# A change to a kernel

A Trainium2 kernel in raw Bass. Each change is traced through the code before it is run; then its result is given, and at the end why.

## The inputs

From the reference program:

~~~python
D_MODEL = 1024
BATCH = 1
SEQ = 512
DEPTH = 1
DEC_BATCH = 8
DEC_SEQ = 4
PAST_LEN = 4096
PAGE_SIZE = 128
SC_DIM = D_MODEL
SC_CONV_W = 3
SSD_EXPAND = 2
SSD_INNER = SSD_EXPAND * D_MODEL
SSD_HEADDIM = 64
SSD_HEADS = SSD_INNER // SSD_HEADDIM
SSD_GROUPS = 4
SSD_STATE = 128
SSD_CONV_W = 4
SSD_CONV_DIM = SSD_INNER + 2 * SSD_GROUPS * SSD_STATE
SSD_CHUNK = 128
MEM_LEN = 256
MEM_HEADS = 4
MEM_HEAD_DIM = D_MODEL // MEM_HEADS
MEM_DIM = MEM_HEADS * MEM_HEAD_DIM
N_BRANCHES = 3
IN_SIZES = (SC_DIM, SC_DIM, SC_DIM, SSD_INNER, SSD_CONV_DIM, SSD_HEADS, MEM_DIM, N_BRANCHES * D_MODEL)
IN_PROJ_DIM = 3 * SC_DIM + SSD_INNER + SSD_CONV_DIM + SSD_HEADS + MEM_DIM + N_BRANCHES * D_MODEL
N_EXP_GROUPS = 4
EXP_PER_GROUP = 8
N_EXPERTS = N_EXP_GROUPS * EXP_PER_GROUP
EXP_TOPK = 2
EXP_FF = 512
MOE_BLOCK = 128
ALPHA = (2 * DEPTH) ** 0.25
BETA = (8 * DEPTH) ** -0.25
LN_EPS = 1e-5
RMS_EPS = 1e-6
kernel_name = "hybrid_sconv_ssd_memxattn_hiermoe_deepnorm_step"
~~~

The reference program's inputs, by name, type and shape:

~~~text
x_prompt: float32 [1, 512, 1024]
x_sample: float32 [8, 4, 1024]
mem_prompt: float32 [1, 256, 1024]
cache_mem_k: float32 [1, 8, 256, 4, 256]
cache_mem_v: float32 [1, 8, 256, 4, 256]
state_sconv: float32 [1, 8, 2, 1024]
state_ssd_conv: float32 [1, 8, 3, 3072]
state_ssd: float32 [1, 8, 32, 64, 128]
w_in: float32 [1, 1024, 12320]
w_sconv: float32 [1, 3, 1024]
w_sconv_out: float32 [1, 1024, 1024]
w_ssd_conv: float32 [1, 4, 3072]
b_ssd_conv: float32 [1, 3072]
ssd_dt_bias: float32 [1, 32]
ssd_a_log: float32 [1, 32]
ssd_d: float32 [1, 32]
ssd_norm_w: float32 [1, 2048]
w_ssd_out: float32 [1, 2048, 1024]
w_mem_k: float32 [1, 1024, 1024]
w_mem_v: float32 [1, 1024, 1024]
w_mem_out: float32 [1, 1024, 1024]
w_o: float32 [1, 1024, 1024]
ln1_g: float32 [1, 1024]
ln1_b: float32 [1, 1024]
w_router_grp: float32 [1, 1024, 4]
b_router_grp: float32 [1, 4]
w_router_exp: float32 [1, 1024, 32]
b_router_exp: float32 [1, 32]
w_exp_in: float32 [1, 32, 1024, 1024]
w_exp_out: float32 [1, 32, 512, 1024]
ln2_g: float32 [1, 1024]
ln2_b: float32 [1, 1024]
~~~

## The kernel

This version passes the check below. Parts that the changes do not touch are left out, as marked.

~~~python
from contextlib import ExitStack, contextmanager
import concourse.bass as bass
from concourse import mybir
F32 = mybir.dt.float32
F32R = mybir.dt.float32r
I32 = mybir.dt.int32
U32 = mybir.dt.uint32
ALU = mybir.AluOpType
ACT = mybir.ActivationFunctionType
AX = mybir.AxisListType
ds = bass.ds
P = 128
D = 1024
KT = D // P
SEQ, NSEQ, LS = 512, 8, 4
SAMP = NSEQ * LS
T = SEQ + SAMP
HT = T // 2
TT = -(-T // P)
TPAD = TT * P
INNER, HEADS, HD, GROUPS, NS = 2048, 32, 64, 4, 128
HG = HEADS // GROUPS
GT = HG * HD // P
XT = INNER // P
CT = XT + 2 * GROUPS
CHUNKS = SEQ // P
MEM, MH, MHD = 256, 4, 256
NG, EPG, NE, FF = 4, 8, 32, 512
ALPHA = 2.0 ** 0.25
LN_EPS, RMS_EPS = 1e-5, 1e-6
SLAB = 1024
RING = 4
TMP = 576
UP3, UP4 = SEQ + 2 + NSEQ * (LS + 2), SEQ + 3 + NSEQ * (LS + 3)
N_X, N_S, N_Z, N_B, N_A, N_KV, N_M, N_O = 24, 32, 16, 24, 16, 16, 16, 8
DENSE = N_X + N_S + N_Z + N_B + N_A + N_KV + N_M + N_O
STEPS = GROUPS * CHUNKS
# ... lines 38 to 41 left out
ESLAB = 12
ERAW, ESPL = 12, 4
NB = NE + 1
OV0 = DENSE + NB * ESLAB
# ... lines 46 to 53 stand in the diff
    def done(self, ins):
        ins.then_inc(self.sem, 1)
        self.n += 1
        return ins
    def sync(self):
        self.eng.wait_ge(self.sem, self.n + self.shift)
    @contextmanager
    def loop(self, times, steps):
        start = self.n
        with self.eng.Fori(0, times) as i:
            self.shift = i * steps
            yield i
        assert self.n - start == steps, (self.n - start, steps)
        self.shift, self.n = 0, start + times * steps
def build(nc, A):
    with ExitStack() as ctx:
        at = [nc.sbuf_base + 31 & ~31]
        def place(name, shape, dt=F32, base=None):
            size = 4
            for s in shape[1:]:
                size *= s
            size = size + 31 & ~31
            where = at[0] if base is None else base
            if base is None:
                at[0] += size
            assert where + size <= nc.sbuf_usable_end, (name, where + size - nc.sbuf_usable_end)
            return nc.alloc_sbuf_tensor_at(name, shape, dt, offset=where)
# ... lines 81 to 84 left out
        def sem(name):
            return ctx.enter_context(nc.semaphore(name))
        ps = ctx.enter_context(nc.psum_tensor("ps", [P, 8, 512], F32))
        cst = place("cst", [P, CW])
# ... lines 89 to 91 left out
        acs_tok = place("acs_tok", [P, TT, HEADS])
        dte_tok = place("dte_tok", [P, TT, HEADS])
        dec = place("dec", [P, CHUNKS, HEADS])
        decs = place("decs", [P, NSEQ, HEADS])
        small = place("small", [P, 48])
# ... lines 97 to 99 left out
        normw = place("normw", [P, XT])
# ... lines 101 to 104 left out
        xh = place("xh", [P, KT, T], F32R, r_x)
        xl = place("xl", [P, KT, T], F32R, r_x + KT * T * 4)
        tmp_at = at[0]
        tmp = place("tmp", [P, RING, TMP])
# ... lines 109 to 111 left out
        r_m = region(KT * T * 4)
        merged = place("merged", [P, KT, T], F32, r_m)
        hT = place("hT", [P, 2, HG * HD], F32, r_m)
        bc = place("bc", [P, 2, HG, P], F32, r_m + 8192)
        r_v = at[0]
# ... lines 117 to 125 stand in the diff
        cvnew = place("cvnew", [P, CT, NSEQ + 1, 3], F32, t0 + 2304)
        xraw = place("xraw", [P, KT, TPAD], F32, r_m)
        wdt = place("wdt", [P, KT, HEADS], F32, t0 + 4896)
# ... lines 129 to 132 left out
        s0 = t0
        Ef = place("Ef", [P, 2, GT, P], F32, s0)
        xdt = place("xdt", [P, HG * HD], F32, s0 + 4096)
        xdtd = place("xdtd", [P, HG * HD], F32, s0 + 6144)
        btok = place("btok", [P, NS], F32, s0 + 8192)
# ... lines 138 to 163 stand in the diff
        mv = place("mv", [P, 2, D], F32, r_t)
        mmh = place("mmh", [P, KT, MEM], F32R, r_t + 8192)
        mml = place("mml", [P, KT, MEM], F32R, r_t + 16384)
# ... lines 167 to 223 left out
        x_in = [sem(f"x_in{i}") for i in range(4)]
        raw_in = [sem(f"raw_in{i}") for i in range(RING)]
        w_hi = sem("w_hi")
        w_lo = sem("w_lo")
        w_free = sem("w_free")
        evac = sem("evac")
        tmp_free = sem("tmp_free")
        dve_c, pool_c = sem("dve_c"), sem("pool_c")
        x_hi, x_lo = sem("x_hi"), sem("x_lo")
        dt_mm, dt_v, dt_a, acs_st = sem("dt_mm"), sem("dt_v"), sem("dt_a"), sem("acs_st")
        pads, silu_done = sem("pads"), sem("silu_done")
        bc_in, ef_in = [sem(f"bc_in{i}") for i in range(2)], [sem(f"ef_in{i}") for i in range(2)]
        pe_a, pe_b, seg, mexp, mready, xdtd_ready, grp_done = (
# ... lines 237 to 248 stand in the diff
                 "g_in0 g_in1 sc_out0 sc_out1 cur cur_ov fin_in0 fin_in1 gate_v gd_a f_mm f_v f_a f_sd f_p f_st ov_p on").split()
        Z = {n_: sem("z_" + n_) for n_ in names}
        eraw_in = [sem(f"eraw_in{i}") for i in range(ERAW)]
        S0, U0, n, u = {}, {}, 0, 0
        for name, slabs, units in (("X", N_X, 24), ("S", N_S, 32), ("Z", N_Z, 16), ("B", N_B, 16), ("A", N_A, 16),
                                   ("KV", N_KV, 0), ("M", N_M, 16), ("O", N_O, 0)):
            S0[name], U0[name] = n, u
            n, u = n + slabs, u + units
# ... lines 257 to 262 stand in the diff
            return 16 * (b // RING + 1) if i is None else i * (16 * k // RING) + 16 * (b // RING + 1)
        def prompt_sample(flat, pad):
            w = LS + pad
# ... lines 266 to 270 left out
        def _(sp_):
            def load(b, i=None, k=0):
                sp_.wait_ge(w_lo, ix(b + 1, i, k))
                src = A["slabs"][b] if i is None else A["slabs"][ds(ix(b, i, k), 1)].rearrange("o p n -> p (o n)")
                sp_.dma_start(raw[:, b % RING], src).then_inc(raw_in[b % RING], 16)
# ... lines 276 to 290 left out
            sp_.dma_start(cst[:], A["cst"]).then_inc(in_sem["cst"], 16)
            sp_.dma_start(wsc[:], A["wsc"]).then_inc(in_sem["conv"], 16)
            sp_.dma_start(sprev[:], A["sprev"]).then_inc(in_sem["conv"], 16)
            sp_.dma_start(normw[:], A["normw"]).then_inc(in_sem["norm"], 16)
# ... lines 295 to 312 left out
            def load_ef(it):
                g, c = divmod(it, CHUNKS)
                e = g * (CHUNKS - 1) + c - 1
                cols = A["acs"][HG * g:HG * g + HG, c * P:c * P + P].rearrange("(t two) l -> two t l", two=2)
                for half in range(2):
                    sp_.dma_start(Ef[HD * half:HD * half + HD, e % 2], cols[half].partition_broadcast(HD)).then_inc(ef_in[e % 2], 16)
            def spill(j):
# ... lines 320 to 328 left out
            for it in range(STEPS):
                b = S0["S"] + 2 * it
                if it + 2 < STEPS:
                    sp_.wait_ge(mexp, it + 1)
# ... lines 333 to 339 left out
                if it + 2 < STEPS and (it + 2) % CHUNKS:
                    sp_.wait_ge(grp_done, it + 1)
                    load_ef(it + 2)
                load(b + RING + 1)
# ... lines 344 to 372 stand in the diff
            sp_.dma_start(al[:].bitcast(F32), A["ald"].rearrange("k p t -> p k t")).then_inc(Z["a_in"], 16)
            sp_.dma_start(memraw[:], A["memT"]).then_inc(Z["mem_in"], 16)
            stream(S0["A"] + RING, N_A + N_KV, 4)
            sp_.wait_ge(Z["kv_a"], 1)
            sp_.dma_start(A["mk"].rearrange("(m p) d -> p m d", p=P), mk[:]).then_inc(stored, 16)
            sp_.wait_ge(Z["kv_a"], 2)
# ... lines 379 to 384 left out
            sp_.wait_ge(w_free, RING + S0["O"])
# ... lines 386 to 435 left out
            def rows(ap, t):
# ... lines 437 to 451 left out
        def _(pe):
            pe.sem_inc(w_free, RING)
            def slab_unit(b, ub, sh, sl, i=None, k=0, ku=0, first=True, last=True, koff=0):
                pe.wait_ge(w_lo, ix(b + RING + 1, i, k))
                if first:
                    pe.wait_ge(evac, ix(ub + 1, i, ku))
                s = b % RING
                for kk in range(KT):
                    col = slice(kk * P, kk * P + P)
                    for m, (w, x) in enumerate(((wh, sh), (wh, sl), (wl, sh))):
                        for half in range(2):
                            r = nc.tensor.matmul(ps[:, 2 * (ub % 2) + half, 0:HT], w[:, s, col],
                                                 x[:, koff + kk, half * HT:half * HT + HT],
                                                 start=first and kk == 0 and m == 0,
                                                 stop=last and kk == KT - 1 and m == 2)
                r.then_inc(w_free, 1)
# ... lines 468 to 488 left out
            pe.wait_ge(in_sem["cst"], 16)
# ... lines 490 to 513 left out
            for it in range(STEPS):
                g, c = divmod(it, CHUNKS)
                b, u, at_ = S0["S"] + 2 * it, U0["S"] + 2 * it, slice(c * P, c * P + P)
# ... lines 517 to 529 left out
                pe.wait_ge(mready, it + 1)
                pe.wait_ge(btok_ready, it + 1)
                for h in range(HG):
                    nc.tensor.matmul(ps[HD * (h % 2):HD * (h % 2) + HD, 6, (h // 2) * P:(h // 2) * P + P],
                                     xdt[:, h * HD:h * HD + HD], Mt[:, it % 2, h], start=True, stop=True)
# ... lines 535 to 588 stand in the diff
                        pe.wait_ge(Z["a_in"], 32)
                    src = (ah, al) if m >= 2 else (xh, xl)
                    slab_unit(S0["A"] + m, U0["A"] + m, *src, i, 4, 4)
            pe.wait_ge(evac, 2 + U0["M"])
            pe.wait_ge(Z["mem_lo"], 1)
            for what in range(2):
                if what:
                    pe.wait_ge(Z["kv_a"], 1)
# ... lines 597 to 817 left out
        def _(act):
            act.sem_inc(evac, 2)
            def split(b, i=None, k=0):
                act.wait_ge(raw_in[b % RING], fills(b, i, k))
                act.wait_ge(w_free, ix(b + 1, i, k))
                nc.scalar.activation(wh[:, b % RING], raw[:, b % RING], ACT.Copy).then_inc(w_hi, 1)
            def pair(ub):
                return ps[:, 2 * (ub % 2):2 * (ub % 2) + 2, 0:HT]
            def take(b, ub, i=None, k=0, ku=0):
                act.wait_ge(w_free, ix(b + RING + 1, i, k))
                act.wait_ge(tmp_free, ix(ub + 1, i, ku))
            def evacuate(b, ub, func, i=None, k=0, ku=0):
                take(b, ub, i, k, ku)
                nc.scalar.activation(tmp[:, ub % RING, 0:T].rearrange("p (h t) -> p h t", h=2), pair(ub), func).then_inc(evac, 1)
# ... lines 832 to 839 left out
            def conv_in(m, dst, first, i=None):
# ... lines 841 to 848 left out
                row = cv[:, m % 2]
# ... lines 850 to 875 left out
            def decays(it):
# ... lines 877 to 884 left out
                for h in range(HG):
                    r = nc.scalar.activation(Mt[:, it % 2, h], bc[:, it % 2, h], ACT.Relu, scale=-1.0,
                                             bias=acs_tok[:, c, g * HG + h:g * HG + h + 1])
# ... lines 888 to 912 left out
            for it in range(STEPS):
                b, k, r = S0["S"] + 2 * it, it // 4, 2 * (it % 4)
                act.wait_ge(pe_a, it + 1)
                nc.scalar.activation(btok[:], ps[:, 6, 0:P], ACT.Copy).then_inc(btok_ready, 1)
# ... lines 917 to 925 left out
                evacuate_s(r + 1, k)
                if it % 4 == 1:
# ... lines 928 to 965 stand in the diff
                split(b + 2)
                if m == 7:
                    act.wait_ge(Z["mem_in"], 16)
                    nc.scalar.activation(mmh[:], memraw[:], ACT.Copy).then_inc(Z["mem_hi"], 1)
            for what in range(2):
                for kk in range(KT):
                    split(S0["KV"] + KT * what + kk + 2)
                act.wait_ge(w_free, RING + S0["KV"] + KT * (what + 1))
                if what:
                    act.wait_ge(Z["mem_lo"], 1)
                for m in range(2):
                    r = nc.scalar.activation((mk, mv)[what][:, m].rearrange("p (h n) -> p h n", h=2), ps[:, 2 * m:2 * m + 2, :], ACT.Copy)
                r.then_inc(Z["kv_a"], 1)
# ... lines 979 to 982 left out
            def softmax(it):
# ... lines 984 to 986 left out
                nc.scalar.activation(prob[:, it % 2], ps[:, 4 + it % 2, 0:MEM], ACT.Exp, bias=stat[:, 1, it:it + 1],
                                     scale=MHD ** -0.5, accum_out=stat[:, 2, it:it + 1]).then_inc(Z["sm_exp"], 1)
# ... lines 989 to 1096 left out
            last = DENSE + KT + ESLAB * (NE - 1)
# ... lines 1098 to 1126 left out
        def _(pool):
            pool.wait_ge(in_sem["conv"], 64)
            with pool.Fori(0, CT // 4) as i:
                for m in range(4):
# ... lines 1131 to 1134 left out
                    pool.wait_ge(tmp_free, ix(m + 1, i, 4))
                    nc.gpsimd.tensor_copy(seqs[:, :, 0:3], cvprev[:, tile].rearrange("p o b l -> p (o b) l"))
                    nc.gpsimd.memset(slot[:, 0:3], 0.0).then_inc(pads, 1)
                    pool.wait_ge(evac, ix(m + 3, i, 4))
# ... lines 1139 to 1173 stand in the diff
            p_.sync()
            pool.dma_start(A["vtab"].rearrange("(b s) o -> b (s o)", s=P), vinit[:]).then_inc(Z["tab_st"], 16)
            pool.wait_ge(w_free, RING + DENSE)
# ... lines 1177 to 1197 left out
                pool.sem_inc(Z["on"], 1)
# ... lines 1199 to 1207 left out
                pool.sem_inc(Z["on"], 1)
# ... lines 1209 to 1232 left out
                    pool.sem_inc(Z["on"], 1)
# ... lines 1234 to 1240 left out
                    pool.sem_inc(Z["on"], 1)
# ... lines 1242 to 1250 left out
        def _(dve):
# ... lines 1252 to 1256 left out
            def low(b, i=None, k=0):
                dve.wait_ge(w_hi, ix(b + 1, i, k))
                s = b % RING
                v.tensor_tensor(wl[:, s], raw[:, s], wh[:, s].bitcast(F32), ALU.subtract).then_inc(w_lo, 1)
# ... lines 1261 to 1273 left out
                dve.wait_ge(in_sem["cst"], 16)
# ... lines 1275 to 1338 left out
            def conv_a(j):
# ... lines 1340 to 1345 left out
                row, w_ = vrow[:, 0:n_], lambda k: wsc[:, j, k:k + 1]
# ... lines 1347 to 1359 left out
            def product_a(j):
                ub = triple(j)[2]
                t_, w = tmp[:, ub % RING], LS + 2
# ... lines 1363 to 1373 left out
            for it in range(STEPS):
                g, c = divmod(it, CHUNKS)
                s, b, k, at_ = it % 2, S0["S"] + 2 * it, it // 4, slice(c * P, c * P + P)
                of8 = lambda t_: t_[:, c, g * HG:g * HG + HG].unsqueeze(2).to_broadcast([P, HG, HD])
# ... lines 1378 to 1392 left out
                tiles, h3 = xs[:, g * GT:g * GT + GT, at_], as8(hT[:, g % 2])
                intra = ps[:, 6, :].rearrange("p (j t) -> p j t", j=GT)
                if c:
# ... lines 1396 to 1404 left out
                    v.tensor_tensor(h3, h3, as8(ps[:, 4, :]), ALU.add).then_inc(grp_done, 1)
                else:
# ... lines 1407 to 1411 left out
                    v.tensor_copy(h3, as8(ps[:, 4, :])).then_inc(grp_done, 1)
                low(b + 3)
                if it % 4 == 1:
                    product_a(2 * k)
                if it % 4 == 2:
                    conv_a(2 * k + 1)
# ... lines 1418 to 1496 stand in the diff
                if m % 4 >= 2:
                    dve.wait_ge(evac, u + 3)
                    g_, y_ = tmp[:, m % 4 - 2, 0:T], tmp[:, m % 4, 0:T]
# ... lines 1500 to 1503 left out
                if m % 4 == 3:
                    c_.sync()
                    dve.sem_inc(tmp_free, 4)
                if m == 8:
                    dve.wait_ge(Z["mem_hi"], 1)
                    v.tensor_tensor(mml[:], memraw[:], mmh[:].bitcast(F32), ALU.subtract).then_inc(Z["mem_lo"], 1)
# ... lines 1510 to 1512 left out
            v.tensor_copy(mkT[:].rearrange("p (a f) m -> p a (f m)", a=4), ps[:, 4:8, :]).then_inc(Z["mkT_v"], 1)
# ... lines 1514 to 1564 left out
            for t in range(TT):
                n = min(P, T - t * P)
                row = x1[0:n, t, 0:512]
# ... lines 1568 to 1687 left out
            def h_low(n_, i=None, k=0):
                dve.wait_ge(Z["hT_hi"], ix(n_ + 1, i, k))
                v.tensor_tensor(hTl[:].rearrange("p k q -> p (k q)"), ps[:, 4, :], hTh[:].rearrange("p k q -> p (k q)").bitcast(F32),
                                ALU.subtract).then_inc(Z["hT_lo"], 1)
            def y_out(n_, s, bend, i=None, k=0, kb=0, fill=None):
                dve.wait_ge(w_free, ix(RING + bend + 1, i, kb))
                if fill is not None or n_ >= 2:
                    dve.wait_ge(Z[f"sc_out{s}"], fill if fill is not None else ix(16 * (n_ // 2), i, 16))
                v.tensor_copy(yb[:, s, 512:1024], ps[:, 6, :]).then_inc(Z["y_ev1"], 1)
            for b in range(3):
# ... lines 1698 to 1704 stand in the diff
                elow(DENSE + b)
            hidden(0)
# ... lines 1707 to 1724 left out
            last = DENSE + KT + ESLAB * (NE - 1)
# ... lines 1726 to 1769 left out
def kernel(**inputs):
# ... lines 1771 to 1773 left out
    I = {k: np.asarray(v)[0] if np.asarray(v).ndim and k not in ("x_prompt", "x_sample", "mem_prompt") else np.asarray(v)
# ... lines 1775 to 1778 left out
    def cols(w):
        return w.reshape(w.shape[0] // P, P, *w.shape[1:]).transpose(1, 0, *range(2, w.ndim + 1))
    w = I["w_in"]
    o_b, o_c, o_x, o_z = 0, D, 2 * D, 3 * D
# ... lines 1783 to 1785 left out
    o_g = o_q + D
    def pick(a, m):
        return tiles(w[:, a:a + m])
    def mix(*lists):
        return [t for group in zip(*lists) for t in group]
    b_in = [tiles(I["w_ssd_out"][h * D:(h + 1) * D]) for h in range(2)]
# ... lines 1792 to 1794 left out
    scanned, gated = [], []
    for k in range(0, KT, 2):
# ... lines 1797 to 1803 stand in the diff
    x = np.concatenate([I["x_prompt"].reshape(SEQ, D), I["x_sample"].reshape(SAMP, D), np.zeros((TPAD - T, D), np.float32)])
    conv = lambda a: np.concatenate([a[..., INNER:], a[..., :INNER]], -1)
    tri = np.triu(np.ones((P, P), np.float32))
    same = np.kron(np.eye(NSEQ, dtype=np.float32), np.ones((LS, LS), np.float32))
    cst = np.zeros((P, CW), np.float32)
    cst[:, C_ID:C_ID + P] = np.eye(P)
    cst[:, C_TRI:C_TRI + P] = tri
# ... lines 1811 to 1816 stand in the diff
    cst[:, C_IOTA:C_IOTA + NE] = NE - np.arange(NE)
    cst[:, C_E128:C_E128 + NE] = P * np.arange(NE)
# ... lines 1819 to 1840 left out
    A, arrays = {}, {}
    for name, a in ins.items():
        arrays["in_" + name] = np.ascontiguousarray(a)
        A[name] = nc.dram_tensor("in_" + name, a.shape, mybir.dt.from_np(a.dtype), kind="ExternalInput").ap()
    for name, shape in SHAPES.items():
        A[name] = nc.dram_tensor("out_" + name, shape, F32, kind="ExternalOutput").ap()
    A["acs"] = nc.dram_tensor("acs_dram", (HEADS, T), F32).ap()
# ... lines 1848 to 1865 left out
~~~

## The check

Each version is built for the chip and then run in the instruction-level simulator with its race detector on. The run must end, and the outputs must be finite and agree with the reference within bounds. A version can fail by a data race, a semaphore race, a deadlock, NaN or inf, wrong values, a read of memory that it has not written, or a refusal by the build. The simulator fills memory that was never written with NaN and refuses most reads of bytes that still belong to an earlier tile. The race detector takes semaphore waits and drains, with what follows from them, as order. Queue order serves between TensorE's matmuls and transposes, except in the row-tile case below; on another engine it does not order a compute instruction's write after an earlier compute instruction's read, whatever the distance. It also counts as data races, when nothing orders them, two engines on one PSUM bank and 32-partition quadrant, reads included; two matmuls from different row tiles of one tiling mode into one bank and quadrant; and two Pool instructions in which different Q7 cores both read or both write the same 16 partitions, the cores being counted from each operand's start partition. A wait on an engine's compute instruction covers its earlier compute instructions. Most reads of SBUF or PSUM bytes last written under another tensor's name are refused, padding included.

## Change 1, to the kernel above

~~~diff
--- before.py
+++ after.py
@@ -46,8 +46,8 @@
 SKIP = 1 << 20
 C_ID, C_TRI, C_STRI, C_SUF, C_ONE = 0, 128, 256, 384, 512
 C_STRIS, C_SUFS, C_BM, C_IOTA, C_E128, C_TOK, C_G = 640, 672, 704, 712, 744, 776, 786
-C_OB, C_VAL = 790, 798
-CW = 800
+C_OB, C_VAL, C_MEAN = 790, 798, 800
+CW = 928
 class Count:
     def __init__(self, eng, sem):
         self.eng, self.sem, self.n, self.shift = eng, sem, 0, 0
@@ -117,9 +117,9 @@
         at[0] += KT * T * 4
         r_hi = region(XT * T * 4)
         xs = place("xs", [P, XT, T], F32, r_hi)
-        yh = place("yh", [P, XT, T], F32R, r_hi)
+        yl = place("yl", [P, XT, T], F32R, r_hi)
         r_t = at[0]
-        yl = place("yl", [P, XT, T], F32R, r_t)
+        yh = place("yh", [P, XT, T], F32R, r_t)
         BC = place("BC", [P, 2 * GROUPS, T], F32, r_t)
         t0 = r_t + 2 * GROUPS * T * 4
         cvprev = place("cvprev", [P, CT, NSEQ, 3], F32, t0)
@@ -138,26 +138,24 @@
         cbm = place("cbm", [P, P], F32, s0 + 8704)
         Mt = place("Mt", [P, 2, HG, P], F32, s0 + 9216)
         yt = place("yt", [P, GT, P], F32, s0 + 17408)
-        stg_s = place("stg_s", [P, GT + 1, SAMP], F32, s0)
-        M_s = place("M_s", [SAMP, HG, SAMP], F32, s0 + 1280)
-        bc_s = place("bc_s", [SAMP, HEADS, SAMP], F32, s0 + 3328)
-        xdt_s = place("xdt_s", [SAMP, HG * HD], F32, s0 + 7424)
-        E_s = place("E_s", [P, XT, SAMP], F32, s0 + 9472)
-        cbm_s = place("cbm_s", [SAMP, SAMP], F32, s0 + 11520)
-        xdtd_s = place("xdtd_s", [SAMP, GROUPS, HG * HD], F32, s0 + 11776)
-        btok_s = place("btok_s", [SAMP, GROUPS * NS], F32, s0 + 19968)
-        btok_m = place("btok_m", [SAMP, 2, GROUPS * NS], F32, s0)
-        ysb = place("ysb", [P, XT, SAMP], F32, s0 + 4096)
-        scr = place("scr", [P, XT, SAMP], F32, s0 + 7424)
+        ssum = place("ssum", [P, GROUPS, T], F32, r_t)
+        xdtd_s = place("xdtd_s", [SAMP, GROUPS, HG * HD], F32, r_t + 4 * GROUPS * T)
+        M_s = place("M_s", [SAMP, HEADS, SAMP], F32, s0)
+        E_s = place("E_s", [P, XT, SAMP], F32, s0 + 4096)
+        xdt_s = place("xdt_s", [SAMP, HG * HD], F32, s0 + 6144)
+        btok_s = place("btok_s", [SAMP, GROUPS * NS], F32, s0 + 8192)
+        btok_m = place("btok_m", [SAMP, 2, GROUPS * NS], F32, s0 + 10240)
+        cbm_s = place("cbm_s", [SAMP, SAMP], F32, s0 + 14336)
+        BCs = place("BCs", [P, 2 * GROUPS, SAMP], F32, s0 + 14464)
+        zs = place("zs", [P, XT, SAMP], F32, s0 + 15488)
+        ysb = place("ysb", [P, XT, SAMP], F32, s0 + 17536)
         hs = [place(f"hs{i}", [P, HEADS * HD], F32, r_m + 8192 * i) for i in range(2)]
         at[0] = s0 + 20480
         up = place("up", [P, UP3])
+        scr = place("scr", [P, XT, SAMP], F32, s0 + 20480)
         vrow = place("vrow", [P, UP3], F32, r_m + 4096)
         cv = place("cv", [P, 2, TMP], F32, r_v + 3072)
-        sq = place("sq", [P, GT, T], F32, r_m)
-        yn = place("yn", [P, 2, T], F32, r_m + 4 * GT * T)
-        ssum = place("ssum", [P, T], F32, r_m + 4 * (GT + 2) * T)
-        rst = place("rst", [P, T], F32, r_m + 4 * (GT + 3) * T)
+        rst = place("rst", [P, GROUPS, T], F32, tmp_at)
         ah = place("ah", [P, KT, T], F32R, r_hi)
         al = place("al", [P, KT, T], F32R, r_hi + 4 * KT * T)
         memraw = place("memraw", [P, KT, MEM], F32, r_t)
@@ -237,12 +235,12 @@
             sem("pe_a"), sem("pe_b"), sem("seg"), sem("mexp"), sem("mready"), sem("xdtd_ready"), sem("grp_done"))
         btok_ready = sem("btok_ready")
         stored = sem("stored")
-        sm_in, sa, sb_, sst_in, sst_pe, sst_mul, sst_add, sst_out = (
-            sem("sm_in"), sem("sa"), sem("sb_"), [sem("sst_in0"), sem("sst_in1")], sem("sst_pe"), sem("sst_mul"),
+        sm_in, sa, sb_, sst_in, sst_pe, sst_add, sst_out = (
+            sem("sm_in"), sem("sa"), sem("sb_"), [sem("sst_in0"), sem("sst_in1")], sem("sst_pe"),
             sem("sst_add"), [sem("sst_out0"), sem("sst_out1")])
         dt_v1, sst_y, sm_btok = sem("dt_v1"), sem("sst_y"), sem("sm_btok")
-        s_stg, s_grp, s_e = sem("s_stg"), sem("s_grp"), sem("s_e")
-        names = ("sq_done ss_done rms_mm rms_a yn_ready yh_done yl_done prod ah_done al_done spill a_in mem_in mem_hi mem_lo kv_a mkT_mm mkT_v "
+        s_free, s_bc = sem("s_free"), sem("s_bc")
+        names = ("z_prod sq_done ss_done rms_mm rst_ln rst_done yn_ready yh_done yl_done prod ah_done al_done spill a_in mem_in mem_hi mem_lo kv_a mkT_mm mkT_v "
                  "kv_st kvb_in0 kvb_in1 sc_mm sm_neg sm_exp sm_p pt_mm pt_a o_mm o_hi o_lo s_sT kvb_used "
                  "mg_t mg_a mg_v xt_in ln_in o_bank o_tile xpre ln_sd ln_mul ln_add x1_st tr_mm tr_a lg_mm r1_v r1_a r2_v rank_mm nov_v "
                  "nov_mm slot_v tab_st scat vload gi_v xT_mm xg_hi xg_lo sil h_v hT_mm hT_hi hT_lo y_ev0 y_ev1 "
@@ -257,6 +255,7 @@
         ident = cst[:, C_ID:C_ID + P]
         tri = cst[:, C_TRI:C_TRI + P]
         ones = cst[:, C_ONE:C_ONE + P]
+        mean = cst[:, C_MEAN:C_MEAN + P]
         def ix(b, i=None, k=0):
             return b if i is None else i * k + b
         def fills(b, i=None, k=0):
@@ -344,29 +343,33 @@
             spill(KT - 1)
             store_h(GROUPS - 1)
             cols = A["acs"][:, SEQ:T]
-            sp_.dma_start(bc_s[:], cols.partition_broadcast(SAMP)).then_inc(sm_in, 16)
+            sp_.dma_start(M_s[:], cols.partition_broadcast(SAMP)).then_inc(sm_in, 16)
             for half in range(2):
                 sp_.dma_start(E_s[HD * half:HD * half + HD],
                               cols.rearrange("(t two) l -> two t l", two=2)[half].partition_broadcast(HD)
                               ).then_inc(sm_in, 16)
             sp_.dma_start(A["snew"], snew[:]).then_inc(stored, 16)
             sp_.wait_ge(stored, 96)
-            for b in range(NSEQ):
+            def load_h(b):
                 if b >= 2:
                     sp_.wait_ge(sst_out[b % 2], 16 * (b // 2))
                 sp_.dma_start(hs[b % 2][:], A["h0"][b]).then_inc(sst_in[b % 2], 16)
-                if b >= 1:
-                    sp_.wait_ge(sst_add, b)
-                    sp_.dma_start(A["h_sample"][b - 1], hs[(b - 1) % 2][:]).then_inc(sst_out[(b - 1) % 2], 16)
-            sp_.wait_ge(sst_add, NSEQ)
-            sp_.dma_start(A["h_sample"][NSEQ - 1], hs[(NSEQ - 1) % 2][:]).then_inc(sst_out[(NSEQ - 1) % 2], 16)
-            for b in range(2):
-                sp_.wait_ge(sst_out[b], 16 * NSEQ // 2)
+            def store_hs(b):
+                sp_.wait_ge(sst_add, GROUPS * (b + 1))
+                sp_.dma_start(A["h_sample"][b], hs[b % 2][:]).then_inc(sst_out[b % 2], 16)
+            load_h(0)
+            load_h(1)
+            for z in range(N_Z):
+                load(S0["Z"] + RING + z)
+                if 6 <= z < 6 + NSEQ:
+                    store_hs(z - 6)
+                if 7 <= z < 5 + NSEQ:
+                    load_h(z - 5)
             def stream(first, count, k):
                 with sp_.Fori(0, count // k) as i:
                     for m in range(k):
                         load(first + m, i, k)
-            stream(S0["Z"] + RING, N_Z + N_B, 4)
+            stream(S0["B"] + RING, N_B, 4)
             sp_.wait_ge(Z["spill"], 32 * KT)
             sp_.wait_ge(w_free, RING + S0["A"])
             sp_.dma_start(ah[:].bitcast(F32), A["ahd"].rearrange("k p t -> p k t")).then_inc(Z["a_in"], 16)
@@ -535,54 +538,71 @@
                 pe.wait_ge(xdtd_ready, it + 1)
                 nc.tensor.matmul(ps[:, 4, :], btok[:], xdtd[:], start=True, stop=True).then_inc(pe_b, 1)
                 slab_unit(b + 1, u + 1, xh, xl)
-            for g in range(GROUPS):
-                pe.wait_ge(s_stg, g + 1)
-                if g == 0:
-                    pe.wait_ge(grp_done, STEPS)
-                else:
-                    pe.wait_ge(mready, CHUNKS * GROUPS + g)
-                    pe.wait_ge(btok_ready, CHUNKS * GROUPS + g)
+            def sample_in(g):
+                if g:
+                    pe.wait_ge(s_free, g)
                 for j in range(GT):
-                    nc.tensor.transpose(ps[0:SAMP, 4, j * P:j * P + P], stg_s[:, j], ident)
-                nc.tensor.transpose(ps[0:SAMP, 5, 0:P], stg_s[:, GT], ident)
-                nc.tensor.matmul(ps[0:SAMP, 5, P:P + SAMP], stg_s[:, GT], BC[:, GROUPS + g, SEQ:T], start=True, stop=True
-                                 ).then_inc(sa, 1)
-                pe.wait_ge(mready, CHUNKS * GROUPS + g + 1)
+                    nc.tensor.transpose(ps[0:SAMP, 4, j * P:j * P + P], xs[:, g * GT + j, SEQ:T], ident)
+                nc.tensor.transpose(ps[0:SAMP, 5, 0:P], BCs[:, g], ident)
+                nc.tensor.matmul(ps[0:SAMP, 5, P:P + SAMP], BCs[:, g], BCs[:, GROUPS + g], start=True, stop=True).then_inc(sa, 1)
+            def sample_out(g):
+                pe.wait_ge(mready, STEPS + g + 1)
                 for h in range(HG):
                     col = (g * GT + h // 2) * SAMP
                     r = nc.tensor.matmul(ps[HD * (h % 2):HD * (h % 2) + HD, 6, col:col + SAMP],
-                                         xdt_s[:, h * HD:h * HD + HD], M_s[:, h], start=True, stop=True)
+                                         xdt_s[:, h * HD:h * HD + HD], M_s[:, g * HG + h], start=True, stop=True)
                 r.then_inc(sb_, 1)
-            pe.wait_ge(xdtd_ready, CHUNKS * GROUPS + GROUPS)
-            pe.wait_ge(evac, 2 + U0["Z"])
-            for b in range(NSEQ):
+            def state_y(b):
                 pe.wait_ge(sst_in[b % 2], 16 * (b // 2 + 1))
                 for j in range(XT):
                     r = nc.tensor.matmul(ps[:, 7, j * SAMP + LS * b:j * SAMP + LS * b + LS], hs[b % 2][:, j * P:j * P + P],
-                                     BC[:, GROUPS + j // GT, SEQ + LS * b:SEQ + LS * b + LS], start=True, stop=True)
+                                         BCs[:, GROUPS + j // GT, LS * b:LS * b + LS], start=True, stop=True)
                 r.then_inc(sst_y, 1)
+            def state_add(b, g):
+                n_ = GROUPS * b + g
                 pe.wait_ge(sm_btok, b + 1)
-                if b:
-                    pe.wait_ge(sst_add, b)
-                for g in range(GROUPS):
-                    r = nc.tensor.matmul(ps[:, g, :], btok_m[:, b % 2, g * NS:g * NS + NS], xdtd_s[:, g], start=True, stop=True)
-                r.then_inc(sst_pe, 1)
-            pe.wait_ge(sst_add, NSEQ)
-            with pe.Fori(0, N_Z // 4) as i:
-                for m in range(4):
-                    slab_unit(S0["Z"] + m, U0["Z"] + m, xh, xl, i, 4, 4)
-                pe.wait_ge(Z["ss_done"], ix(2, i, 1))
-                for half in range(2):
-                    r = nc.tensor.matmul(ps[:, 4 + half, 0:HT], ones, ssum[:, half * HT:half * HT + HT], start=True, stop=True)
-                r.then_inc(Z["rms_mm"], 1)
-            with pe.Fori(0, 2) as i:
-                for m in range(4):
-                    b, u = S0["B"] + 3 * m, U0["B"] + 2 * m
-                    slab_unit(b, u, xh, xl, i, 12, 8)
-                    if m == 0:
-                        pe.wait_ge(Z["yl_done"], XT)
-                    slab_unit(b + 1, u + 1, yh, yl, i, 12, 8, last=False)
-                    slab_unit(b + 2, u + 1, yh, yl, i, 12, 8, first=False, koff=KT)
+                if n_ >= 2:
+                    pe.wait_ge(sst_add, n_ - 1)
+                nc.tensor.matmul(ps[:, 4 + g % 2, :], btok_m[:, b % 2, g * NS:g * NS + NS], xdtd_s[:, g], start=True, stop=True
+                                 ).then_inc(sst_pe, 1)
+            def z_unit(z):
+                slab_unit(S0["Z"] + z, U0["Z"] + z, xh, xl)
+            z_unit(0)
+            pe.wait_ge(grp_done, STEPS)
+            pe.wait_ge(s_bc, 1)
+            sample_in(0)
+            for g in range(GROUPS):
+                z_unit(g + 1)
+                sample_out(g)
+                if g + 1 < GROUPS:
+                    sample_in(g + 1)
+            pe.wait_ge(xdtd_ready, STEPS + GROUPS)
+            for b in range(NSEQ):
+                state_y(b)
+                state_add(b, 0)
+                state_add(b, 1)
+                z_unit(GROUPS + 1 + b)
+                state_add(b, 2)
+                state_add(b, 3)
+            for z in range(GROUPS + 1 + NSEQ, N_Z):
+                z_unit(z)
+            def mean_square(g, bank):
+                pe.wait_ge(tmp_free, RING + U0["Z"] + GT * (g + 1))
+                nc.tensor.matmul(ps[:, bank, :], mean, ssum[:, g, 0:SEQ], start=True, stop=True).then_inc(Z["rms_mm"], 1)
+            for g in range(3):
+                mean_square(g, 4 + g)
+            for j in range(KT):
+                slab_unit(S0["B"] + j, U0["B"] + j, xh, xl)
+                if j == 0:
+                    pe.wait_ge(Z["rst_ln"], 1)
+                    mean_square(3, 4)
+                    pe.wait_ge(Z["ss_done"], 1)
+                    nc.tensor.matmul(ps[:, 7, 0:GROUPS * SAMP], mean, ssum[:, :, SEQ:T], start=True, stop=True).then_inc(Z["rms_mm"], 1)
+            pe.wait_ge(Z["yl_done"], XT)
+            for j in range(KT):
+                b, u = S0["B"] + KT + 2 * j, U0["B"] + KT + j
+                slab_unit(b, u, yh, yl, last=False)
+                slab_unit(b + 1, u, yh, yl, first=False, koff=KT)
             with pe.Fori(0, N_A // 4) as i:
                 for m in range(4):
                     if m == 2:
@@ -928,38 +948,53 @@
                     high_a(2 * k)
             act.wait_ge(Z["spill"], 32 * KT)
             act.wait_ge(sm_in, 48)
-            nc.scalar.activation(E_s[:], E_s[:], ACT.Exp).then_inc(s_e, 1)
-            for g in range(GROUPS):
-                act.wait_ge(seg, STEPS + g + 1)
-                nc.scalar.activation(M_s[:], M_s[:], ACT.Exp).then_inc(mexp, 1)
-            act.wait_ge(s_grp, 1)
+            nc.scalar.activation(E_s[:], E_s[:], ACT.Exp)
+            act.wait_ge(seg, STEPS + 1)
+            nc.scalar.activation(M_s[:], M_s[:], ACT.Exp).then_inc(mexp, 1)
+            act.wait_ge(s_bc, 1)
+            def square(z):
+                act.wait_ge(Z["z_prod"], z + 1)
+                out = tmp[:, z % RING, 0:SEQ] if z % GT else ssum[:, z // GT, 0:SEQ]
+                nc.scalar.activation(out, xs[:, z, 0:SEQ], ACT.Square).then_inc(Z["sq_done"], 1)
+            for z in range(N_Z):
+                b, u = S0["Z"] + z, U0["Z"] + z
+                take(b, u)
+                nc.scalar.activation(zs[:, z], pair(u)[:, 1, HT - SAMP:HT], ACT.Silu)
+                nc.scalar.activation(tmp[:, z % RING, 0:T].rearrange("p (h t) -> p h t", h=2), pair(u), ACT.Silu).then_inc(evac, 1)
+                split(b + 2)
+                if z:
+                    square(z - 1)
+            def high_y(j):
+                act.wait_ge(Z["yn_ready"], j + 1)
+                nc.scalar.activation(yh[:, j], xs[:, j], ACT.Copy).then_inc(Z["yh_done"], 1)
+            def log_rms(g, bank):
+                act.wait_ge(Z["rms_mm"], g + 1)
+                nc.scalar.activation(rst[:, g, 0:SEQ], ps[:, bank, :], ACT.Ln, bias=small[:, 40:41]).then_inc(Z["rst_ln"], 1)
+            square(N_Z - 1)
+            act.wait_ge(tmp_free, RING + U0["Z"] + N_Z)
+            for g in range(3):
+                log_rms(g, 4 + g)
             for b in range(2):
                 act.wait_ge(sst_out[b], 16 * NSEQ // 2)
-            with act.Fori(0, N_Z // 4) as i:
-                act.wait_ge(Z["ss_done"], ix(1, i, 1))
-                for m in range(4):
-                    b, u = S0["Z"] + m, U0["Z"] + m
-                    evacuate(b, u, ACT.Silu, i, 4, 4)
-                    split(b + 2, i, 4)
-                    act.wait_ge(tmp_free, ix(u + RING + 1, i, 4))
-                    nc.scalar.activation(sq[:, m], xs[:, ds(ix(m, i, 4), 1)].rearrange("p o t -> p (o t)"), ACT.Square
-                                         ).then_inc(Z["sq_done"], 1)
-                act.wait_ge(Z["rms_mm"], ix(1, i, 1))
-                nc.scalar.activation(rst[:].rearrange("p (h t) -> p h t", h=2), ps[:, 4:6, 0:HT], ACT.Sqrt,
-                                     bias=small[:, 40:41], scale=1.0 / (GT * P)).then_inc(Z["rms_a"], 1)
-                for j in range(GT):
-                    act.wait_ge(Z["yn_ready"], ix(j + 1, i, 4))
-                    act.sem_inc(Z["on"], 1)
-                    nc.scalar.activation(yh[:, ds(ix(j, i, 4), 1)].rearrange("p o t -> p (o t)"), yn[:, j % 2], ACT.Copy
-                                         ).then_inc(Z["yh_done"], 1)
-            with act.Fori(0, 2) as i:
-                for m in range(4):
-                    b, u = S0["B"] + 3 * m, U0["B"] + 2 * m
-                    evacuate(b, u, ACT.Sigmoid, i, 12, 8)
-                    split(b + 2, i, 12)
-                    split(b + 3, i, 12)
-                    evacuate(b + 2, u + 1, ACT.Copy, i, 12, 8)
-                    split(b + 4, i, 12)
+            for j in range(KT):
+                b, u = S0["B"] + j, U0["B"] + j
+                act.wait_ge(w_free, b + RING + 1)
+                nc.scalar.activation(merged[:, j].rearrange("p (h t) -> p h t", h=2), pair(u), ACT.Sigmoid).then_inc(evac, 1)
+                split(b + 2)
+                if j == 0:
+                    log_rms(3, 4)
+                    act.wait_ge(Z["rms_mm"], 5)
+                    nc.scalar.activation(rst[:, :, SEQ:T], ps[:, 7, 0:GROUPS * SAMP].rearrange("p (g t) -> p g t", g=GROUPS), ACT.Ln,
+                                         bias=small[:, 40:41]).then_inc(Z["rst_ln"], 1)
+                    act.wait_ge(Z["rst_ln"], 5)
+                    nc.scalar.activation(rst[:], rst[:], ACT.Exp, scale=-0.5).then_inc(Z["rst_done"], 1)
+                for t in range(XT * (j - 1) // (KT - 1) if j else 0, XT * j // (KT - 1)):
+                    high_y(t)
+            for j in range(KT):
+                b, u = S0["B"] + KT + 2 * j, U0["B"] + KT + j
+                split(b + 2)
+                evacuate(b + 1, u, ACT.Copy)
+                split(b + 3)
             for m in range(N_A):
                 b, u = S0["A"] + m, U0["A"] + m
                 evacuate(b, u, ACT.Copy if m % 4 >= 2 else ACT.Sigmoid)
@@ -1139,35 +1174,7 @@
                     new = cvnew[:, tile].rearrange("p o b l -> p (o b) l")
                     nc.gpsimd.tensor_copy(new[:, 0], slot[:, SEQ:SEQ + 3])
                     nc.gpsimd.tensor_copy(new[:, 1:NSEQ + 1], seqs[:, :, LS:w]).then_inc(pads, 1)
-            pool.wait_ge(grp_done, STEPS)
-            for g in range(GROUPS):
-                if g:
-                    pool.wait_ge(sa, g)
-                nc.gpsimd.tensor_copy(stg_s[:, 0:GT], xs[:, g * GT:g * GT + GT, SEQ:T])
-                nc.gpsimd.tensor_copy(stg_s[:, GT], BC[:, g, SEQ:T]).then_inc(s_stg, 1)
-            pool.wait_ge(btok_ready, CHUNKS * GROUPS + GROUPS)
-            pool.wait_ge(sb_, GROUPS)
-            pool.wait_ge(mready, CHUNKS * GROUPS + GROUPS)
-            for b in range(NSEQ):
-                if b >= 2:
-                    pool.wait_ge(sst_pe, b - 1)
-                nc.gpsimd.tensor_scalar(btok_m[:, b % 2], btok_s[:], cst[0:SAMP, C_BM + b:C_BM + b + 1], 1.0, ALU.mult, ALU.mult
-                                        ).then_inc(sm_btok, 1)
-                pool.wait_ge(sst_y, b + 1)
-                h3 = hs[b % 2][:].rearrange("p (h d) -> p h d", h=HEADS)
-                nc.gpsimd.tensor_tensor(h3, h3, decs[:, b].unsqueeze(2).to_broadcast([P, HEADS, HD]), ALU.mult).then_inc(sst_mul, 1)
             p_ = Count(pool, pool_c)
-            pool.sem_inc(Z["ss_done"], 1)
-            with p_.loop(N_Z // 4, 2) as i:
-                pool.wait_ge(Z["sq_done"], ix(2, i, 4))
-                p_.done(nc.gpsimd.tensor_tensor(ssum[:], sq[:, 0], sq[:, 1], ALU.add))
-                for m in (2, 3):
-                    pool.wait_ge(Z["sq_done"], ix(m + 1, i, 4))
-                    p_.sync()
-                    r = nc.gpsimd.tensor_tensor(ssum[:], ssum[:], sq[:, m], ALU.add)
-                    if m == 2:
-                        p_.done(r)
-                r.then_inc(Z["ss_done"], 1)
             pool.wait_ge(w_free, RING + S0["O"])
             p_.done(nc.gpsimd.memset(vinit[:], SKIP))
             p_.done(nc.gpsimd.memset(vidx[:, NBLK:NBLK + 1], SKIP))
@@ -1418,79 +1425,114 @@
                 if it % 4 == 3:
                     low_a(2 * k + 1)
                     dve.sem_inc(tmp_free, 2)
+            c_.done(v.memset(small[:, 40:41], RMS_EPS))
+            c_.done(v.memset(small[:, 41:42], LN_EPS))
             dve.wait_ge(grp_done, STEPS)
+            v.tensor_copy(BCs[:], BC[:, :, SEQ:T]).then_inc(s_bc, 1)
             dve.wait_ge(sm_in, 48)
-            for g in range(GROUPS):
+            c_.done(v.tensor_tensor(M_s[:], M_s[:], acs_tok[0:SAMP, CHUNKS].unsqueeze(2).to_broadcast([SAMP, HEADS, SAMP]), ALU.subtract))
+            c_.sync()
+            v.tensor_scalar(M_s[:], M_s[:], 0.0, None, ALU.min).then_inc(seg, 1)
+            def z_product(z):
+                dve.wait_ge(evac, 2 + U0["Z"] + z + 1)
+                v.tensor_tensor(xs[:, z, 0:SEQ], xs[:, z, 0:SEQ], tmp[:, z % RING, 0:SEQ], ALU.mult).then_inc(Z["z_prod"], 1)
+            def z_sum(z):
+                dve.wait_ge(Z["sq_done"], z + 1)
+                if z:
+                    dve.wait_ge(tmp_free, RING + U0["Z"] + z)
+                if z % GT:
+                    row = ssum[:, z // GT, 0:SEQ]
+                    v.tensor_tensor(row, row, tmp[:, z % RING, 0:SEQ], ALU.add).then_inc(tmp_free, 1)
+                else:
+                    dve.sem_inc(tmp_free, 1)
+            def mask(b):
+                if b >= 2:
+                    dve.wait_ge(sst_pe, GROUPS * (b - 1))
+                v.tensor_scalar(btok_m[:, b % 2], btok_s[:], cst[0:SAMP, C_BM + b:C_BM + b + 1], None, ALU.mult).then_inc(sm_btok, 1)
+            def sample(g):
+                of8 = lambda t_: t_[0:SAMP, CHUNKS, g * HG:g * HG + HG].unsqueeze(2).to_broadcast([SAMP, HG, HD])
                 dve.wait_ge(sa, g + 1)
                 if g:
                     dve.wait_ge(sb_, g)
-                as8 = lambda ap: ap.rearrange("p (h d) -> p h d", h=HG)
-                of8 = lambda t_: t_[0:SAMP, CHUNKS, g * HG:g * HG + HG].unsqueeze(2).to_broadcast([SAMP, HG, HD])
+                    dve.wait_ge(xdtd_ready, STEPS + g)
                 c_.done(v.tensor_tensor(as8(xdt_s[:]), as8(ps[0:SAMP, 4, :]), of8(dt_tok), ALU.mult))
-                v.tensor_copy(btok_s[:, g * NS:g * NS + NS], ps[0:SAMP, 5, 0:P]).then_inc(btok_ready, 1)
+                c_.done(v.tensor_copy(btok_s[:, g * NS:g * NS + NS], ps[0:SAMP, 5, 0:P]))
                 c_.done(v.tensor_tensor(cbm_s[:], ps[0:SAMP, 5, P:P + SAMP], cst[0:SAMP, C_STRIS:C_STRIS + SAMP], ALU.mult))
-                for h in range(HG):
-                    r = v.tensor_scalar(M_s[:, h], bc_s[:, g * HG + h], acs_tok[0:SAMP, CHUNKS, g * HG + h:g * HG + h + 1], 0.0,
-                                        ALU.subtract, ALU.min)
-                r.then_inc(seg, 1)
-                c_.sync()
+                c_.sync()
+                dve.sem_inc(s_free, 1)
+                dve.wait_ge(mexp, STEPS + 1)
+                rows = M_s[:, g * HG:g * HG + HG]
+                v.tensor_tensor(rows, rows, cbm_s[:].unsqueeze(1).to_broadcast([SAMP, HG, SAMP]), ALU.mult).then_inc(mready, 1)
                 v.tensor_tensor(as8(xdtd_s[:, g]), as8(xdt_s[:]), of8(dte_tok), ALU.mult).then_inc(xdtd_ready, 1)
-                dve.wait_ge(mexp, CHUNKS * GROUPS + g + 1)
-                v.tensor_tensor(M_s[:], M_s[:], cbm_s[:].unsqueeze(1).to_broadcast([SAMP, HG, SAMP]), ALU.mult).then_inc(mready, 1)
+            def add_state(b, g):
+                dve.wait_ge(sst_pe, GROUPS * b + g + 1)
+                part = hs[b % 2][:, g * HG * HD:(g + 1) * HG * HD]
+                v.tensor_tensor(part, part, ps[:, 4 + g % 2, :], ALU.add).then_inc(sst_add, 1)
+            low(S0["Z"] + 2)
+            for g in range(GROUPS):
+                sample(g)
+                low(S0["Z"] + g + 3)
+                z_product(g)
+                if g:
+                    z_sum(g - 1)
+            mask(0)
             for b in range(NSEQ):
-                dve.wait_ge(sst_pe, b + 1)
-                dve.wait_ge(sst_mul, b + 1)
-                v.tensor_tensor(hs[b % 2][:].rearrange("p (g n) -> p g n", g=GROUPS), hs[b % 2][:].rearrange("p (g n) -> p g n", g=GROUPS),
-                                ps[:, 0:GROUPS, :], ALU.add).then_inc(sst_add, 1)
+                z = GROUPS + 1 + b
+                h3 = hs[b % 2][:].rearrange("p (h d) -> p h d", h=HEADS)
+                dve.wait_ge(sst_y, b + 1)
+                c_.done(v.tensor_tensor(h3, h3, decs[:, b].unsqueeze(2).to_broadcast([P, HEADS, HD]), ALU.mult))
+                c_.sync()
+                add_state(b, 0)
+                add_state(b, 1)
+                low(S0["Z"] + z + 2)
+                z_product(z - 1)
+                z_sum(z - 2)
+                if b + 1 < NSEQ:
+                    mask(b + 1)
+                add_state(b, 2)
+                add_state(b, 3)
             as16 = lambda ap: ap.rearrange("p (j t) -> p j t", j=XT)
             xsmp = xs[:, :, SEQ:T]
-            dve.wait_ge(s_e, 1)
             dve.wait_ge(sb_, GROUPS)
             c_.done(v.tensor_tensor(ysb[:], as16(ps[:, 7, :]), E_s[:], ALU.mult))
             c_.done(v.tensor_tensor(scr[:], xsmp, dskip[:].unsqueeze(2).to_broadcast([P, XT, SAMP]), ALU.mult))
             c_.sync()
             c_.done(v.tensor_tensor(ysb[:], ysb[:], scr[:], ALU.add))
             c_.sync()
-            v.tensor_tensor(xsmp, ysb[:], as16(ps[:, 6, :]), ALU.add).then_inc(s_grp, 1)
-            c_.done(v.memset(small[:, 40:41], RMS_EPS))
-            c_.done(v.memset(small[:, 41:42], LN_EPS))
-            dve.wait_ge(s_grp, 1)
+            c_.done(v.tensor_tensor(ysb[:], ysb[:], as16(ps[:, 6, :]), ALU.add))
+            for z in range(GROUPS + 1 + NSEQ, N_Z):
+                low(S0["Z"] + z + 2)
+                z_product(z - 1)
+                z_sum(z - 2)
+            z_product(N_Z - 1)
             c_.sync()
-            with c_.loop(N_Z // 4, 1) as i:
-                for m in range(4):
-                    b, u = S0["Z"] + m, U0["Z"] + m
-                    tile = xs[:, ds(ix(m, i, 4), 1)].rearrange("p o t -> p (o t)")
-                    dve.wait_ge(evac, ix(u + 3, i, 4))
-                    v.tensor_tensor(tile, tile, tmp[:, m % RING, 0:T], ALU.mult).then_inc(tmp_free, 1)
-                    low(b + 2, i, 4)
-                dve.wait_ge(Z["rms_a"], ix(1, i, 1))
-                dve.wait_ge(tmp_free, ix(U0["Z"] + 4 + RING, i, 4))
-                c_.done(v.reciprocal(rst[:], rst[:]))
-                c_.sync()
-                def norm_low(j):
-                    dve.wait_ge(Z["yh_done"], ix(j + 1, i, 4))
-                    tile = yh[:, ds(ix(j, i, 4), 1)].rearrange("p o t -> p (o t)").bitcast(F32)
-                    v.tensor_tensor(yl[:, ds(ix(j, i, 4), 1)].rearrange("p o t -> p (o t)"), yn[:, j % 2], tile, ALU.subtract
-                                    ).then_inc(Z["yl_done"], 1)
-                for j in range(GT):
-                    at_ = ds(ix(j, i, 4), 1)
-                    if j >= 2:
-                        dve.wait_ge(Z["yl_done"], ix(j - 1, i, 4))
-                    v.scalar_tensor_tensor(yn[:, j % 2], xs[:, at_].rearrange("p o t -> p (o t)"), normw[:, at_], rst[:],
-                                           ALU.mult, ALU.mult).then_inc(Z["yn_ready"], 1)
-                    if j:
-                        norm_low(j - 1)
-                norm_low(GT - 1)
-                dve.wait_ge(Z["yl_done"], ix(GT, i, 4))
-            with c_.loop(2, 0) as i:
-                for m in range(4):
-                    b, u = S0["B"] + 3 * m, U0["B"] + 2 * m
-                    low(b + 2, i, 12)
-                    low(b + 3, i, 12)
-                    dve.wait_ge(evac, ix(u + 4, i, 8))
-                    v.tensor_tensor(merged[:, ds(ix(m, i, 4), 1)].rearrange("p o t -> p (o t)"), tmp[:, 2 * m % RING, 0:T],
-                                    tmp[:, (2 * m + 1) % RING, 0:T], ALU.mult).then_inc(tmp_free, 2)
-                    low(b + 4, i, 12)
+            c_.done(v.tensor_tensor(xsmp, ysb[:], zs[:], ALU.mult))
+            c_.sync()
+            c_.done(v.tensor_tensor(scr[:], xsmp, xsmp, ALU.mult))
+            c_.sync()
+            v.tensor_reduce(ssum[:, :, SEQ:T], scr[:].rearrange("p (g j) t -> p g t j", g=GROUPS), AX.X, ALU.add).then_inc(Z["ss_done"], 1)
+            z_sum(N_Z - 2)
+            z_sum(N_Z - 1)
+            low(S0["B"] + 2)
+            def low_y(j):
+                dve.wait_ge(Z["yh_done"], j + 1)
+                v.tensor_tensor(yl[:, j], xs[:, j], yh[:, j].bitcast(F32), ALU.subtract).then_inc(Z["yl_done"], 1)
+            for j in range(1, KT):
+                low(S0["B"] + j + 2)
+                dve.wait_ge(Z["rst_done"], 1)
+                for t in range(XT * (j - 1) // (KT - 1), XT * j // (KT - 1)):
+                    v.scalar_tensor_tensor(xs[:, t], xs[:, t], normw[:, t:t + 1], rst[:, t // GT], ALU.mult, ALU.mult
+                                           ).then_inc(Z["yn_ready"], 1)
+                    if t:
+                        low_y(t - 1)
+            low_y(XT - 1)
+            dve.sem_inc(tmp_free, KT)
+            for j in range(KT):
+                b, u = S0["B"] + KT + 2 * j, U0["B"] + KT + j
+                low(b + 2)
+                dve.wait_ge(evac, u + 3)
+                v.tensor_tensor(merged[:, j], merged[:, j], tmp[:, u % RING, 0:T], ALU.mult).then_inc(tmp_free, 1)
+                low(b + 3)
             for m in range(N_A):
                 b, u = S0["A"] + m, U0["A"] + m
                 low(b + 2)
@@ -1698,7 +1740,7 @@
                 elow(DENSE + b)
                 if b == 2:
                     dve.wait_ge(Z["vload"], 16)
-                    dve.wait_ge(pool_c, 3 + 4 * 2)
+                    dve.wait_ge(pool_c, 3)
                     v.tensor_scalar(gidx[:], vidx[:], 1, None, ALU.logical_shift_right).then_inc(Z["gi_v"], 1)
             x_low(0, 0)
             for b in range(3, KT + 3):
@@ -1797,7 +1839,7 @@
         scanned += [sc[k], sx[k], sb[k], sc[k + 1], sx[k + 1], sb[k + 1], sq_[k], sq_[k + 1]]
         gated += [ga[k], ga[k + 1], ya[k], ya[k + 1]]
     stream = [*pick(o_xbc + INNER, 2 * GROUPS * NS), *pick(o_xbc, INNER),
-              *scanned, *pick(o_z, INNER), *mix(pick(o_g + D, D), b_in[0], b_in[1]),
+              *scanned, *pick(o_z, INNER), *pick(o_g + D, D), *mix(b_in[0], b_in[1]),
               *gated, *chunks(I["w_mem_k"]), *chunks(I["w_mem_v"]),
               *mix(pick(o_g + 2 * D, D), tiles(I["w_mem_out"])), *wo]
     assert len(stream) == DENSE
@@ -1811,6 +1853,7 @@
     cst[:, C_STRI:C_STRI + P] = np.triu(np.ones((P, P)), 1)
     cst[:, C_SUF:C_SUF + P] = np.tril(np.ones((P, P)), -1)
     cst[:, C_ONE:C_ONE + P] = 1
+    cst[:, C_MEAN:C_MEAN + P] = 1 / (GT * P)
     cst[:SAMP, C_STRIS:C_STRIS + SAMP] = tri[:SAMP, :SAMP] * same
     cst[:SAMP, C_SUFS:C_SUFS + SAMP] = np.tril(np.ones((SAMP, SAMP)), -1) * same
     cst[:SAMP, C_BM:C_BM + NSEQ] = np.kron(np.eye(NSEQ), np.ones((LS, 1)))
~~~

### Trace

1. Hunks in order.
- Constants: `C_MEAN` at 800, `CW` 928.
- Layout: `yl` takes `r_hi` (over `xs`), `yh` takes `r_t`. `ssum` and `xdtd_s` lie over `BC`. `M_s`, `E_s`, `BCs`, `zs`, `ysb` are replaced from `s0`, `scr` lies over `up`, `rst` over `tmp`.
- Semaphores: `s_free`, `s_bc`, `z_prod`, `rst_ln`, `rst_done` in; `sst_mul`, `s_stg`, `s_grp`, `s_e`, `rms_a` out.
- SP: Z loads unrolled with `load_h`/`store_hs`.
- PE: Z units interleaved with sample and state matmuls, then mean matmuls (banks 4 to 6), then B as 8 gate units and 8 pairs, with the last two mean matmuls (banks 4 and 7) behind the first gate unit.
- ACT: `zs`, squares, Ln/Exp, `yh`; gates go to `merged`.
- Pool: sample work and sums removed. DVE: takes them over.
- Small: `pool_c` wait 3, weight order, mean constant.

2. Sizes. `ssum` is 4·544·4 = 8704 bytes and `xdtd_s` 8192, ending at 16896, inside `BC`'s 17408. `M_s` 0–4096, `E_s` to 6144, `xdt_s` to 8192, `btok_s` to 10240, `btok_m` to 14336, `cbm_s` to 14464, `BCs` to 15488, `zs` to 17536, `ysb` to 19584, all before `up` at 20480; no overlap. `yh` needs 34816 bytes from `r_t`, so it ends at `s0` + 17408, as the old `yl` did. Growth is 512 bytes of `cst`; the total cannot be formed.

3. Does anything overwrite `BC` while it is read? DVE waits `grp_done` at 16, copies `BCs`, increments `s_bc`. ACT writes `ssum` only after `s_bc` 1. DVE writes `xdtd_s` after the `c_.sync()` behind the `M_s` subtract, and that wait covers the copy. PE's scan reads precede `grp_done`. Ordered.

4. `M_s`: DMA, `sm_in` 48, subtract, sync, min with `seg`; ACT waits `seg` STEPS+1 and increments `mexp`; `sample` waits `mexp` STEPS+1. The removed `s_e` guarded `E_s`: its Exp is queued before `M_s`'s Exp, so the `mexp` wait covers it.

5. `sample(g)`/`sample_in(g)`. Trip 0: banks 4 and 5 filled, `sa` 1, DVE reads, syncs, `s_free` 1; PE's `sample_in(1)` waits 1. For g=1, rewriting `xdt_s` and `cbm_s` waits `sb_` 1 and `xdtd_ready` STEPS+1, which cover PE's and DVE's old reads. g=3 is the same; then PE waits `xdtd_ready` STEPS+4 before bank 4 is reused. PE reads `xs` columns 512–543 while `z_product` writes 0–511; disjoint.

6. Does the Z interleave deadlock? After S, lows stand at Z+1. PE runs `z_unit(0)` without new DVE work; ACT evacuates and splits Z+2, so DVE's first `low` proceeds. At g, `low(Z+g+3)` needs ACT trip g+1, hence `z_unit(g+1)`, which PE issues after `sample_in(g)` and before `sample_out(g)`. ACT's `square(g-1)` needs `z_product(g-1)`, already issued. At b=0, `low(Z+7)` needs ACT trip 5, thus `z_unit(5)`, after `state_add(0,1)`, which needs only `mask(0)` and `xdtd_s`. At b=7 the low is Z+14, loaded by SP at z=10, before the store of state 7 at z=13. No cycle.

7. `hs` slots. SP loads state 2 at z=7 after waiting `sst_out[0]` 16; the store of state 0 is at z=6 behind `sst_add` 4. State 7 loads at z=12 behind the store of 5 at z=11. DVE scales after `sst_y`, syncs, then adds. Banks 4 and 5: `state_add` n waits `sst_add` n−1, so add n−2 has finished. `btok_m`: `mask(b)` waits `sst_pe` 4(b−1), which is the end of state b−2. `decs` was written earlier by ACT or DVE on lines left out; the `mexp` wait covers earlier ACT work.

8. `tmp_free`. With U0 of Z 56, the value entering is 60. Unit 4 needs 61, given by `z_sum(0)`; at group starts `dve.sem_inc(tmp_free, 1)` is a sequencer increment. Can it fire before `tmp` is read? No: it follows a wait on `sq_done`, which follows `z_prod`, the product's own completion. Sums chain through the wait RING+56+z. After z=15 the value is 76.

9. Are the mean matmuls' banks free? `mean_square(0,4)` waits only `z_sum(3)`, while DVE's state reads of bank 4 come later. However PE has already run `z_unit(15)`, which waits on `low(Z+15)`, queued after all `add_state` calls and after the reads of banks 6 and 7. Closed. Group 3 reuses bank 4 after `rst_ln` 1, and bank 7 waits `ss_done`.

10. `rst` over `tmp`: ACT waits 76 before Ln, so every `tmp` read is over. Five `rst_ln` increments cover all 544 columns of each group before the Exp in place. The next `tmp` write is B unit 80, needing `tmp_free` 81. `dve.sem_inc(tmp_free, KT)` raises 76 to 84 after `low_y(15)`, whose `yh_done` wait follows the last read of `rst`. The final count is 92 = RING + 88, as A expects.

11. `yh`/`yl`: `yn_ready`, ACT copy to `yh`, `yh_done`, DVE writes `yl` over the `xs` tile just read. `yh` covers `ssum`, `xdtd_s`, `BCs`, `zs`: their PE reads precede `sst_out` and `rms_mm`, and their DVE reads precede `tmp_free` 76; ACT waits on each. ACT and DVE use the same tile ranges per j (j=1: 0–1, j=7: 13–15), so neither waits on a later trip.

12. `merged` over `hs`: ACT waits both `sst_out` at 64. B splits run to B+9, then B+10 and up to A+1; host order is 8 gates then pairs, matching `S0["B"] + KT + 2 * j`. `memraw`, `ah` and `al` load after all B units.

13. Numbers. `zs` takes columns 240–271 of the second half, tokens 512–543. Mean is 1/512; Ln plus eps, then Exp at −0.5, is the inverse root. EPS memsets precede `s_bc`. Pool's loop added 8 to `pool_c`, so 11 becomes 3. Removed `act.sem_inc(Z["on"], 1)`: no wait on it is printed.

14. Operands. One matmul has `ssum[:, :, SEQ:T]` (4×32) moving into a flat 128 columns. Element counts agree; the Trainium skill gives no rule against a later free dim. Ln, Square and Silu are ScalarE functions, and Pool touches no PSUM.

15. Weighing: the riskiest new access is bank 4 under `mean_square(0, 4)`, closed by the `w_lo` wait inside `z_unit(15)`. Residual doubt lies in the matmul shape, the space total and the left-out users of `Z["on"]`. Nothing printed yields a failure, so a pass is forecast.

Verdict before the run: it passes the check (chance of passing: 75 in 100).

### Result

The version passed the check. It also gave the right result on a Trainium2 chip.

## Why change 1 passed

A near version failed with a semaphore race:

~~~text
SemaphoreRace: PE (I-4894) waits for semaphore $116 tmp_free >= 72, which can be met by DVE (I-11767) (incremented it to 72) and also by DVE (I-11773) (incremented it to 73): on hardware the wait may pass after either.
~~~

From that version to this one:

~~~diff
--- before.py
+++ after.py
@@ -1439,8 +1439,8 @@
             def z_sum(z):
                 dve.wait_ge(Z["sq_done"], z + 1)
+                if z:
+                    dve.wait_ge(tmp_free, RING + U0["Z"] + z)
                 if z % GT:
                     row = ssum[:, z // GT, 0:SEQ]
-                    if z % GT > 1:
-                        dve.wait_ge(tmp_free, RING + U0["Z"] + z)
                     v.tensor_tensor(row, row, tmp[:, z % RING, 0:SEQ], ALU.add).then_inc(tmp_free, 1)
                 else:
@@ -1505,5 +1505,4 @@
                 z_product(z - 1)
                 z_sum(z - 2)
-            low(S0["B"] + 2)
             z_product(N_Z - 1)
             c_.sync()
@@ -1515,4 +1514,5 @@
             z_sum(N_Z - 2)
             z_sum(N_Z - 1)
+            low(S0["B"] + 2)
             def low_y(j):
                 dve.wait_ge(Z["yh_done"], j + 1)
~~~

The place most easily broken is PE's `pe.wait_ge(tmp_free, RING + U0["Z"] + GT * (g + 1))`. U0 of Z is 24 + 32 = 56, so for g=2 it waits for 72, meaning `z_sum(0)` to `z_sum(11)` are done. `z_sum(11)` increments on completion of its add into `ssum`. `z_sum(12)` starts a group and uses a bare `dve.sem_inc(tmp_free, 1)`, which the PSUM skill page says does not wait for earlier engine work to complete.

The near version waited only `if z % GT > 1`, so nothing held that increment behind the add. By the counts in the message, I-11767 is the add of `z_sum(11)`, to 72, and I-11773 the bare increment of `z_sum(12)`, to 73: PE could read `ssum` group 2 one sum short. The passing `if z:` makes `z_sum(12)` wait for 60 + 12 = 72 first. That the semaphore wait orders it comes from the code; the verdict on ambiguous increments comes from the message.

Targets 64 and 68 are shielded in the near version. `z_sum(4)` and `z_sum(8)` follow the `c_.sync()` of their own pass over `b`, which covers `z_sum(3)` and `z_sum(7)`; no such sync stands between `z_sum(11)` and `z_sum(12)`. PE's waits are also covered because `z_unit(15)` waits on `low(S0["Z"] + 15)`, queued after `z_sum(10)` but before `z_sum(11)`.

The near version also put `low(S0["B"] + 2)` before `z_product(N_Z - 1)`. ACT's matching split follows `square(N_Z - 1)`, which needs that product: by the printed order a deadlock, though the message reports only the race. The passing version has the low after the sums.

The trace in hindsight. The forecast was right.

Step 8 decided it: "Sums chain through the wait RING+56+z" names the very wait the near version lacked at group starts, though it tests the group-start increment only against `tmp` reads, not against PE's wait for 72. Step 9 rightly recounts the `low(Z+15)` order that frees bank 4. Step 6 stops its deadlock walk at Z+14 and never tests `low(S0["B"] + 2)`, whose place also matters.

The pass settles the open doubts of step 15: the space total, the 4×32 moving operand of step 14, and the removed `Z["on"]` increment of step 13, which rested on left-out lines.

To carry over. When a shared counter is raised both by completing VectorE instructions and by bare `sem_inc`, check that each bare increment a wait does not count is ordered after the increments that the wait counts, or after the wait itself, and test it against every waiter's exact value, other engines' included.
